# A change to a kernel

A Trainium2 kernel in Tile. Each change is traced through the code before it is run; then its result is given, and at the end why.

## The inputs

From the reference program:

~~~python
D_MODEL = 1024
BATCH = 1
SEQ = 1024
DEPTH = 1
N_MEM = 256
MIX_WIDTH = D_MODEL
POOL_WIDTH = MIX_WIDTH // 2
POOL_GROUPS = 4
POOL_GROUP_DIM = POOL_WIDTH // POOL_GROUPS
POOL_WINDOWS = (2, 4, 8, 16)
GLA_VALUE_WIDTH = MIX_WIDTH - POOL_WIDTH
GLA_KEY_WIDTH = GLA_VALUE_WIDTH // 2
GLA_HEADS = 4
GLA_DK = GLA_KEY_WIDTH // GLA_HEADS
GLA_DV = GLA_VALUE_WIDTH // GLA_HEADS
GLA_GATE_RANK = 16
GLA_GATE_NORMALIZER = 16.0
GLA_CHUNK = 64
OFF_Q = POOL_WIDTH
OFF_K = OFF_Q + GLA_KEY_WIDTH
OFF_V = OFF_K + GLA_KEY_WIDTH
OFF_G = OFF_V + GLA_VALUE_WIDTH
OFF_R = OFF_G + GLA_GATE_RANK
IN_PROJ_WIDTH = OFF_R + GLA_VALUE_WIDTH
XATTN_HEADS = 4
XATTN_HEAD_DIM = D_MODEL // XATTN_HEADS
D_FF = 2816
CONV_WIDTH = 3
EPS = 1e-6
kernel_name = 'hybrid_pool_gla_memxattn_convffn'
_drawn_inputs = setup_inputs
def setup_inputs(seed: int = 0) -> dict:
    key = jax.random.key(seed)
    ks = jax.random.split(key, 24)
    f32 = jnp.float32
    L = DEPTH
    def nrm(k, shape, scale):
        return jax.random.normal(k, shape, f32) * scale
    def gain(k, shape):
        return 1.0 + 0.05 * jax.random.normal(k, shape, f32)
    return {
        'x': jax.random.normal(ks[0], (BATCH, SEQ, D_MODEL), f32),
        'mem': jax.random.normal(ks[1], (BATCH, N_MEM, D_MODEL), f32),
        'norm_mix_w': gain(ks[2], (L, D_MODEL)),
        'w_in': nrm(ks[3], (L, D_MODEL, IN_PROJ_WIDTH), D_MODEL ** -0.5),
        'pool_w': nrm(ks[4], (L, POOL_GROUPS, POOL_GROUP_DIM, POOL_GROUP_DIM), POOL_GROUP_DIM ** -0.5),
        'pool_scale': 0.5 + 0.05 * jax.random.normal(ks[5], (L, POOL_WIDTH), f32),
        'gk_w2': nrm(ks[6], (L, GLA_GATE_RANK, GLA_KEY_WIDTH), GLA_GATE_RANK ** -0.5),
        'gk_b': nrm(ks[7], (L, GLA_KEY_WIDTH), 0.1),
        'gla_norm_w': gain(ks[8], (L, GLA_DV)),
        'w_out': nrm(ks[9], (L, MIX_WIDTH, D_MODEL), MIX_WIDTH ** -0.5),
        'norm_xattn_w': gain(ks[10], (L, D_MODEL)),
        'norm_mem_w': gain(ks[11], (L, D_MODEL)),
        'xattn_wq': nrm(ks[12], (L, D_MODEL, D_MODEL), D_MODEL ** -0.5),
        'xattn_wkv': nrm(ks[13], (L, D_MODEL, 2 * D_MODEL), D_MODEL ** -0.5),
        'xattn_wo': nrm(ks[14], (L, D_MODEL, D_MODEL), D_MODEL ** -0.5),
        'norm_ffn_w': gain(ks[15], (L, D_MODEL)),
        'ffn_w_up': nrm(ks[16], (L, D_MODEL, 2 * D_FF), D_MODEL ** -0.5),
        'ffn_conv_w': nrm(ks[17], (L, CONV_WIDTH, 2 * D_FF), CONV_WIDTH ** -0.5),
        'ffn_conv_b': nrm(ks[18], (L, 2 * D_FF), 0.01),
        'ffn_w_down': nrm(ks[19], (L, D_FF, D_MODEL), D_FF ** -0.5),
        'norm_final_w': gain(ks[20], (D_MODEL,)),
    }
def setup_inputs(seed=0):
    import zlib
    import numpy as np
    out = dict(_drawn_inputs(seed))
    spreads = {}
    factors = {'gk_b': 3.033,
     'norm_xattn_w': 8.0,
     'norm_mem_w': 7.453,
     'ffn_conv_b': 48.639,
     'norm_ffn_w': 8.0}
    for name, (base, spread) in spreads.items():
        noise = np.random.default_rng([zlib.crc32(name.encode()), seed]).standard_normal(out[name].shape)
        drawn = base * np.exp(spread * noise) if base else spread * noise
        out[name] = __import__('jax').numpy.asarray(drawn.astype(out[name].dtype))
    for name, factor in factors.items():
        out[name] = (out[name] * factor).astype(out[name].dtype)
    return out
~~~

## The kernel

This version passes the check below. Parts that the changes do not touch are left out, as marked.

~~~python
from contextlib import ExitStack
import concourse.bass as bass
import concourse.tile as tile
from concourse import mybir
from concourse.masks import make_identity
from concourse._compat import with_exitstack
F32 = mybir.dt.float32
F32R = mybir.dt.float32r
AF = mybir.ActivationFunctionType
ALU = mybir.AluOpType
AX = mybir.AxisListType
PSUM = bass.MemoryType.PSUM
P = 128
T = 1024
D = 1024
KT = D // P
TB = 512
NB = T // TB
M = 256
DFF = 2816
NF = DFF // P
EPS = 1e-6
WINDOWS = (2, 4, 8, 16)
HALO = 16
HK = KT // 2
OFF_Q, OFF_K, OFF_V, OFF_R = 512, 768, 1024, 1552
class Pair:
    def __init__(self, hi, lo):
        self.hi, self.lo = hi, lo
    def __getitem__(self, idx):
        return Pair(self.hi[idx], self.lo[idx])
@with_exitstack
def hybrid_layer(ctx: ExitStack, tc: tile.TileContext, x, mem, norm_mix_w, w_in, pool_w, pool_scale,
# ... lines 34 to 36 left out
    const = ctx.enter_context(tc.tile_pool(name="const", bufs=1))
    big = ctx.enter_context(tc.tile_pool(name="big", bufs=40))
    wts = ctx.enter_context(tc.tile_pool(name="wts", bufs=4))
    tmp = ctx.enter_context(tc.tile_pool(name="tmp", bufs=6))
    small = ctx.enter_context(tc.tile_pool(name="small", bufs=8))
    first = ExitStack()
    mixc = first.enter_context(tc.tile_pool(name="mixc", bufs=1))
    psA = ctx.enter_context(tc.tile_pool(name="psA", bufs=5, space=PSUM))
    psB = ctx.enter_context(tc.tile_pool(name="psB", bufs=3, space=PSUM))
    pin = tc.keep_in_program_order
    uid = [0]
    turn = [0]
    def nm(s):
        uid[0] += 1
        return f"{s}{uid[0]}"
    def f4(*shape):
        return big.tile([P, *shape], F32, tag="big", name=nm("f"))
    def r4(*shape):
        return big.tile([P, *shape], F32R, tag="big", name=nm("r"))
    def t2(n=528):
        return tmp.tile([P, n], F32, tag="tmp", name=nm("t"))
    def sc(n):
        return small.tile([P, n], F32, tag="small", name=nm("s"))
    def bankA():
        return psA.tile([P, 512], F32, tag="psA", name=nm("pa"))
    def bankB():
        return psB.tile([P, 512], F32, tag="psB", name=nm("pb"))
    def bankU():
        turn[0] += 1
        return (bankA if turn[0] % 8 in (0, 1, 5, 6, 7) else bankB)()
    def mm3(ps, l, r, start, stop):
        nc.tensor.matmul(ps, l.hi, r.hi, start=start, stop=False)
        nc.tensor.matmul(ps, l.hi, r.lo, start=False, stop=False)
        nc.tensor.matmul(ps, l.lo, r.hi, start=False, stop=stop)
    def split(dst, src, scale=None):
        if scale is None:
            nc.scalar.activation(dst.hi, src, AF.Copy)
            nc.vector.tensor_tensor(dst.lo, src, dst.hi.bitcast(F32), ALU.subtract)
        else:
            nc.scalar.activation(dst.hi, src, AF.Copy, scale=scale)
            nc.vector.scalar_tensor_tensor(dst.lo, src, scale, dst.hi.bitcast(F32), ALU.mult, ALU.subtract)
    def cols(src, c0):
        return chunk((src[:, c0:c0 + P].rearrange("(k p) c -> p k c", p=P), KT, P))
    def rows(src, k0, nk, c0, n, roomy=False):
        return chunk((src[k0 * P:(k0 + nk) * P, c0:c0 + n].rearrange("(k p) c -> p k c", p=P), nk, n), roomy)
    def wunit(src, a, b, roomy=False):
        if roomy:
            t = r4(2, a, b)
            w = Pair(t[:, 0], t[:, 1])
        else:
            w = Pair(wts.tile([P, a, b], F32R, tag="whi", name=nm("wh")),
                     wts.tile([P, a, b], F32R, tag="wlo", name=nm("wl")))
        ia = nc.scalar.activation(w.hi, src, AF.Copy)
        ib = nc.vector.tensor_tensor(w.lo, src, w.hi.bitcast(F32), ALU.subtract)
        if starting:
            pin(ia)
            pin(ib)
        return w
    def chunk(spec, lasting=False):
        src, a, b, roomy = *spec, early[0]
        raw = []
        def issue():
            if not raw:
                raw.append(f4(a, b) if roomy else wts.tile([P, a, b], F32, tag="wraw", bufs=2, name=nm("wr")))
                dma(raw[0], src)
        if roomy:
            issues.append(issue)
        def unit(half):
            issue()
            return wunit(raw[0][:, half * (a // 2):(half + 1) * (a // 2), :], a // 2, b, lasting)
        return [lambda: unit(0), lambda: unit(1)]
    early, issues = [False], []
    class Stream:
        AHEAD = 2
        def __init__(self):
            self.make, self.units, self.pos = [], [], 0
        def load(self, upto):
            while len(self.units) < min(upto, len(self.make)):
                self.units.append(self.make[len(self.units)]())
        def take(self, ahead=AHEAD):
            self.load(self.pos + 1 + ahead)
            w, self.units[self.pos] = self.units[self.pos], None
            self.pos += 1
            return w
    ws = Stream()
    starting, pinned = [True], [True]
    class Job:
        def __init__(self, specs, gen):
            self.specs, self.gen, self.done, self.open, self.limit = specs, gen, False, False, None
    plan = []
    def job(specs, gen):
        j = Job(specs, gen)
        for c in specs:
            ws.make.extend(c)
        plan.append(j)
        return j
    def step():
        if not plan or not plan[0].open:
            return None
        j = plan[0]
        if j.limit is not None:
            if j.limit == 0:
                return None
            j.limit -= 1
        if not hasattr(j.gen, "__next__"):
            j.gen = j.gen()
        for cost in j.gen:
            return cost
        j.done = True
        plan.pop(0)
        return 0.0
    def fill(us):
        while us > 0:
            c = step()
            if c is None:
                return
            us -= c
    def finish(j):
        while not j.done:
            plan[0].open, plan[0].limit = True, None
            step()
    def weave(chain):
        for us in chain:
            fill(us)
    def proj_feat(ps, h, n=TB):
        for k in range(KT):
            if k % 4 == 0:
                w = ws.take()
            mm3(ps, w[:, k % 4, :], h.k(k), k == 0, k == KT - 1)
            yield n * 3 / 2400
    def proj_tok(banks, feat, nk, step_k, n):
        for kc in range(0, nk, step_k // 2):
            w = ws.take()
            for i, ps in enumerate(banks):
                for kk in range(step_k // 2):
                    a = feat.k(kc + kk)
                    mm3(ps, a[:, i * P:(i + 1) * P], w[:, kk, :], kc + kk == 0, kc + kk == nk - 1)
                    yield n * 3 / 2400
    class Feat:
        def __init__(self, n, nk=KT):
            self.per = 1024 // n
            self.hi = [r4(self.per, n) for _ in range(nk // self.per)]
            self.lo = [r4(self.per, n) for _ in range(nk // self.per)]
        def k(self, k):
            return Pair(self.hi[k // self.per][:, k % self.per, :], self.lo[k // self.per][:, k % self.per, :])
        def slot(self, k):
            return Pair(self.hi[k // self.per], self.lo[k // self.per])
        def put(self, k0, nk, c0, n, src, scale=None):
            for j in range(0, nk, self.per):
                m = min(self.per, nk)
                t, o = (k0 + j) // self.per, (k0 + j) % self.per
                split(Pair(self.hi[t][:, o:o + m, c0:c0 + n], self.lo[t][:, o:o + m, c0:c0 + n]),
                      src[:, j:j + m, :], scale)
    class Parts:
        def __init__(self, n, *parts):
            self.n, self.parts = n, list(parts)
        def k(self, k):
            return self.parts[k // self.n].k(k % self.n)
        def slot(self, k):
            return self.parts[k // self.n].slot(k % self.n)
        def put(self, k0, nk, *a):
            self.parts[k0 // self.n].put(k0 % self.n, nk, *a)
    ident = const.tile([P, P], F32, name="ident")
    make_identity(nc, ident)
    halfneg = const.tile([P, 4], F32, name="halfneg")
    nc.gpsimd.memset(halfneg, -0.5)
    def dma(dst, src):
        ins = nc.sync.dma_start(out=dst, in_=src)
        if starting or pinned:
            pin(ins)
    def bcast_row(src, q=nc.gpsimd):
        w = f4(D)
        ins = q.dma_start(out=w, in_=src.partition_broadcast(P))
        if starting:
            pin(ins)
        return w
    def load_x(t):
        xt = f4(D)
        dma(xt, x[t * P:(t + 1) * P, :])
        return xt
    def inv_rms(xt, junk):
        ss, rs = sc(1), sc(1)
        nc.scalar.activation(junk, xt, AF.Square, accum_out=ss)
        nc.gpsimd.tensor_scalar(ss, ss, 1.0 / D, EPS, ALU.mult, ALU.add)
        nc.gpsimd.tensor_tensor(rs, ss, halfneg[:, 0:1], ALU.pow)
        return rs
    def normed(xt, wb):
        y = f4(D)
        nc.vector.scalar_tensor_tensor(y, xt, inv_rms(xt, y), wb, ALU.mult, ALU.mult)
        return y
    def put_T(xn, feat, c0):
        pss = []
        for q in range(2):
            ps = bankB()
            for j in range(4):
                nc.tensor.transpose(ps[:, j * P:(j + 1) * P], xn[:, (4 * q + j) * P:(4 * q + j + 1) * P], ident)
            pss.append(ps.rearrange("p (k c) -> p k c", k=4))
            feat.put(4 * q, 4, c0, P, pss[q])
        return pss
    def norm_feat(tiles, wb, feat, lead=6.0):
        ahead = normed(tiles[0](), wb)
        yield lead
        for i in range(len(tiles)):
            xn = ahead
            if i + 1 < len(tiles):
                ahead = normed(tiles[i + 1](), wb)
            put_T(xn, feat, i * P)
            yield 5.0
    hmix = [None, None]
    vv, gl, kf, qf, rr, mixs = ([None, None] for _ in range(6))
    def vg_job(b):
        def gen():
            v = vv[b] = [f4(2, 512), f4(2, 512)]
            g = gl[b] = t2(64).rearrange("p (t c) -> p t c", t=4)
            for half in range(2):
                banks = [bankA() for _ in range(4)]
                yield from proj_tok([ps[:, 0:264] for ps in banks], hmix[b], KT, 4, 264)
                for i, ps in enumerate(banks):
                    vt = v[i // 2][:, i % 2, :]
                    if half == 0:
                        nc.scalar.activation(vt[:, 0:264], ps[:, 0:264], AF.Copy)
                    else:
                        nc.vector.tensor_copy(g[:, i, :], ps[:, 248:264])
                        nc.scalar.activation(vt[:, 264:512], ps[:, 0:248], AF.Copy)
        return job([rows(w_in, kc, 4, OFF_V + half * 264, 264) for half in range(2) for kc in (0, 4)], gen)
    def feat_job(src, c0, nf, h, evac, n=TB):
        def gen():
            for f in range(nf):
                ps = bankA()
                yield from proj_feat(ps[:, 0:n], h(), n)
                evac(f, ps[:, 0:n])
        return job([cols(src, c0 + f * P) for f in range(nf)], gen)
    def kq_job(b, off, dst):
        def evac(f, ps):
            if f == 0:
                dst[b] = f4(2, TB)
            nc.scalar.activation(dst[b][:, f, :], ps, AF.Copy)
        return feat_job(w_in, off, 2, lambda: hmix[b], evac)
    def r_job(b):
        def evac(f, ps):
            if f == 0:
                rr[b] = [f4(2, TB), f4(2, TB)]
            nc.scalar.activation(rr[b][f // 2][:, f % 2, :], ps, AF.Copy)
        return feat_job(w_in, OFF_R, 4, lambda: hmix[b], evac)
    def pool_mm(b, g, pooled):
        ps = bankB()
        nc.tensor.matmul(ps, poolw[:, g, :], pooled[:, 0:TB], start=True, stop=True)
        split(mixs[b].k(g), ps, pscale(g))
    def pool_job(b):
        def gen():
            pend = None
            for g, w in enumerate(WINDOWS):
                ps = bankA()
                yield from proj_feat(ps, hmix[b])
                pt = t2()
                nc.vector.tensor_copy(pt[:, 0:HALO], phalo[:, g, :])
                nc.scalar.activation(pt[:, HALO:], ps, AF.Copy)
                if b + 1 < NB:
                    nc.vector.tensor_copy(phalo[:, g, :], pt[:, TB:])
                s, o = pt, 0
                for j in range(g + 1):
                    d = 1 << j
                    o += d
                    s2 = t2()
                    nc.vector.tensor_tensor(s2[:, o:], s[:, o:], s[:, o - d:TB + HALO - d], ALU.add)
                    s = s2
                pooled = s2 = t2()
                nc.vector.scalar_tensor_tensor(pooled[:, 0:TB], s[:, HALO:], 1.0 / w, pt[:, HALO:], ALU.mult,
                                               ALU.subtract)
                if b == 0:
                    nc.vector.tensor_tensor(pooled[:, 0:w], s[:, HALO:HALO + w], invcnt[:, 0:w], ALU.mult)
                    nc.vector.tensor_tensor(pooled[:, 0:w], pooled[:, 0:w], pt[:, HALO:HALO + w], ALU.subtract)
                if pend:
                    pool_mm(*pend)
                    yield 0.9
                pend = (b, g, pooled)
            pool_mm(*pend)
        return job([cols(w_in, g * P) for g in range(4)], gen)
    xres = [None] * 8
    tiles = [0]
    def tile_job(src, feat, b, c0):
        def gen():
            us = [ws.take(0) for _ in range(8)]
            tiles[0] = 0
            for i in range(4):
                for h in range(2):
                    ps = bankA()
                    for k in range(KT):
                        mm3(ps[:, 0:256], feat().k(k)[:, i * P:(i + 1) * P], us[4 * h + k // 2][:, k % 2, :],
                            k == 0, k == KT - 1)
                        yield 0.32
                    xr = xres[4 * b + i][:, c0 + h * 256:c0 + (h + 1) * 256]
                    nc.vector.tensor_tensor(xr, ps[:, 0:256], xr, ALU.add)
                tiles[0] = i + 1
        return job([rows(src, kc, 4, c0 + h * 256, 256, h == 1) for h in range(2) for kc in (0, 4)], gen)
    def tok_job(src, feat, b, c0, n, reload=False):
        sk = 1024 // n
        def gen():
            banks = [bankA() for _ in range(4)]
            yield from proj_tok([ps[:, 0:n] for ps in banks], feat(), KT, sk, n)
            if reload:
                for i in range(4):
                    xres[4 * b + i] = load_x(4 * b + i)
            for i in range(4):
                xr = xres[4 * b + i][:, c0:c0 + n]
                nc.vector.tensor_tensor(xr, banks[i][:, 0:n], xr, ALU.add)
        return job([rows(src, kc, sk, c0, n) for kc in range(0, KT, sk)], gen)
    att = {}
    def kmem_evac(f, ps):
        if f == 0:
            att["K"] = Feat(M)
        att["K"].put(f, 1, 0, M, ps.unsqueeze(1))
    def vmem_gen():
        V = att["V"] = [Pair(r4(D), r4(D)) for _ in range(2)]
        for half in range(2):
            banks = [bankA() for _ in range(2)]
            yield from proj_tok(banks, att["m"], KT, 2, 512)
            for i in range(2):
                split(V[i][:, half * 512:(half + 1) * 512], banks[i])
    hx, oo = [None, None], [None, None]
    def q_job(b, hd):
        def evac(f, ps):
            if f == 0:
                att["q", b, hd] = Feat(TB, 2)
            att["q", b, hd].put(f, 1, 0, TB, ps.unsqueeze(1), 0.0625)
        return feat_job(wq, hd * 256, 2, lambda: hx[b], evac)
    J = {}
# ... lines 364 to 373 left out
        for c0 in (0, 512):
# ... lines 375 to 382 left out
    def allow(*keys):
        for k in keys:
            J[k].open = True
    def load_m(i):
        mt = f4(D)
        dma(mt, mem[i * P:(i + 1) * P, :])
        return mt
# ... lines 390 to 395 left out
    for half in range(2):
# ... lines 397 to 400 left out
        rs = inv_rms(xt, y)
        for half in range(2):
# ... lines 403 to 417 left out
    tm = mixc.tile([P, 130], F32, name="tm")
# ... lines 419 to 427 left out
    invcnt = mixc.tile([P, 16], F32, name="invcnt")
    for t in range(16):
        pin(nc.gpsimd.memset(invcnt[:, t:t + 1], 1.0 / (t + 1)))
    glT = mixc.tile([17, TB], F32, name="glT")
    pin(nc.gpsimd.memset(glT, 1.0))
    qbd = mixc.tile([P, 2, 2, P], F32, name="qbd")
    pin(nc.gpsimd.memset(qbd, 0.0))
    state = mixc.tile([P, 2, P], F32, name="state")
    phalo = mixc.tile([P, 4, HALO], F32, name="phalo")
# ... lines 437 to 444 left out
    gkw = mixc.tile([17, 256], F32, name="gkw")
    pin(nc.sync.dma_start(out=gkw[0:16, :], in_=gk_w2))
    pin(nc.sync.dma_start(out=gkw[16:17, :], in_=gk_b.rearrange("(o c) -> o c", o=1)))
    poolw = mixc.tile([P, 4, P], F32, name="poolw")
    pin(nc.sync.dma_start(out=poolw, in_=pool_w.rearrange("g c d -> c g d")))
    vec = const.tile([P, 181], F32, name="vec")
    def make_vec():
        ps = bankB()
        nc.tensor.transpose(ps[:, 0:88], rows_a[0:88, :], ident[0:88, 0:88])
        nc.tensor.transpose(ps[:, 88:181], rows_b[0:93, :], ident[0:93, 0:93])
        nc.vector.tensor_copy(vec, ps[:, 0:181])
    def cw(j, f):
        return vec[:, j * 44 + f:j * 44 + f + 1]
    def cb(f):
        return vec[:, 132 + f:133 + f]
    def pscale(g):
        return vec[:, 176 + g:177 + g]
    gnw = vec[:, 180:181]
    def gla(b):
        lg = f4(4, 256)
        ps = bankB()
# ... lines 466 to 478 left out
        for ps, a in zs:
            nc.scalar.activation(a, a, AF.Exp, scale=-1.0)
        for ps, a in zs:
            nc.scalar.activation(a, a, AF.Ln, bias=1.0)
        for j, (ps, a) in enumerate(zs):
# ... lines 484 to 488 left out
        for c in range(4):
# ... lines 490 to 559 left out
            nc.vector.tensor_tensor(on3, po3, rs.unsqueeze(2).broadcast_to([P, 4, P]), ALU.mult)
            def close(on3=on3, c=c, cs=cs):
                finish(J["r", b])
                if c == 0:
                    for t in rr[b]:
                        nc.scalar.activation(t, t, AF.Silu)
                ps = bankB()
                for h in range(4):
                    nc.tensor.transpose(ps[:, h * P:(h + 1) * P], on3[:, h, :], ident)
                ps3 = ps.rearrange("p (h e) -> p h e", h=4)
                m = t2(512).rearrange("p (h e) -> p h e", h=4)
                for j in range(2):
                    nc.vector.scalar_tensor_tensor(m[:, 2 * j:2 * j + 2, :], ps3[:, 2 * j:2 * j + 2, :], gnw,
                                                   rr[b][j][:, :, cs], ALU.mult, ALU.mult)
                mixs[b].put(4, 4, c * P, P, m)
# ... lines 575 to 665 left out
    H3 = [Feat(TB)]
# ... lines 667 to 669 left out
    TT = {}
    def whole(feat, k0, c0):
        r = t2(512).rearrange("p (k c) -> p k c", k=HK)
        for j in (0, 2):
            h = feat.slot(k0 + j)[:, :, c0:c0 + P]
            pin(nc.gpsimd.tensor_tensor(r[:, j:j + 2, :], h.hi.bitcast(F32), h.lo.bitcast(F32), ALU.add))
        return r
    def less(dst, a, b):
        nc.vector.tensor_tensor(dst, a, b, ALU.subtract)
    def sums(i, b12=None, b22=None, b11=None, b21=None):
        c0 = i * P
        b11 = b11 or whole(H3[0], 0, c0)
        less(b11, b12 or whole(H3[1], 0, c0), b11)
        TT[1].put(0, HK, c0, P, b11)
        t = whole(H3[1], HK, c0) if b22 is None else t2(512).rearrange("p (k c) -> p k c", k=HK)
        less(t, t if b22 is None else b22, b11)
        TT[2].put(0, HK, c0, P, t)
        b21 = b21 or whole(H3[0], HK, c0)
        less(b21, b21, t)
        TT[4].put(0, HK, c0, P, b21)
    def sums3(i):
        c0 = i * P
        b12, b22 = whole(H3[1], 0, c0), whole(H3[1], HK, c0)
        less(b22, b22, b12)
        TT[3].put(0, HK, c0, P, b22)
    plan[0].open = True
# ... lines 696 to 702 left out
    finish(J["wo", 1, 512])
    first.close()
    wsum = ctx.enter_context(tc.tile_pool(name="wsum", bufs=2))
    def s2():
        return wsum.tile([P, 512], F32, tag="wsum", name=nm("ws"))
    late = []
    NPLAIN = 2
    FP = 2
    gs = {}
    raws = [1]
    def conv(ps, f, halo, keep):
        if keep:
            h = sc(2)
            nc.vector.tensor_copy(h, ps[:, TB - 2:TB])
        c = t2(512)
        nc.scalar.activation(c, ps, AF.Identity, bias=cb(f), scale=cw(2, f))
        nc.vector.scalar_tensor_tensor(c[:, 1:], ps[:, 0:TB - 1], cw(1, f), c[:, 1:], ALU.mult, ALU.add)
        nc.vector.scalar_tensor_tensor(c[:, 2:], ps[:, 0:TB - 2], cw(0, f), c[:, 2:], ALU.mult, ALU.add)
        if halo is not None:
            nc.vector.scalar_tensor_tensor(c[:, 0:1], halo[:, 1:2], cw(1, f), c[:, 0:1], ALU.mult, ALU.add)
            nc.vector.scalar_tensor_tensor(c[:, 0:2], halo, cw(0, f), c[:, 0:2], ALU.mult, ALU.add)
        return (c, h) if keep else (c, None)
    def swiglu(f, b, cg, cv):
        nc.scalar.activation(cg, cg, AF.Silu)
        nc.vector.tensor_tensor(cg, cg, cv, ALU.mult)
        g = r4(2, TB)
        gs[f, b] = Pair(g[:, 0, :], g[:, 1, :])
        split(gs[f, b], cg)
    def up_plain(f):
        def gen():
            u, halo, c = {}, {}, {}
            order = [(i, b) for i in range(2) for b in range(NB)]
            if f == 0:
                order = [(i, b) for b in range(NB) for i in range(2)]
            for i, b in order:
                if b == 0:
                    u[i] = [ws.take(0), ws.take(0 if f == 0 else ws.AHEAD)]
                ps = bankA() if f == 0 else bankU()
                for k in range(KT):
                    mm3(ps, u[i][k // HK][:, k % HK, :], H3[b].k(k), k == 0, k == KT - 1)
                    yield 0.65
                def close(i=i, b=b, ps=ps):
                    c[i, b], halo[i] = conv(ps, i * NF + f, halo.get(i), b == 0)
                    if (1 - i, b) in c:
                        swiglu(f, b, c[0, b], c[1, b])
                if f == 0:
                    late.append(close)
                else:
                    close()
        return job([cols(w_up, (off + f) * P) for off in (0, NF)], gen)
    def strassen_units(f):
        st = {}
        def raw(i):
            raws[0] += 1
            pool, tag, bufs = (wsum, "wraw3", 1) if raws[0] % 3 == 0 else (wts, "wraw", 2)
            t = pool.tile([P, KT, P], F32, tag=tag, bufs=bufs, name=nm("wr"))
            c0 = (i * NF + f) * P
            dma(t, w_up[:, c0:c0 + P].rearrange("(k p) c -> p k c", p=P))
            return t[:, 0:HK, :], t[:, HK:KT, :]
        def v4():
            return s2().rearrange("p (k c) -> p k c", k=HK)
        def a11():
            st[11], st[12] = raw(0)
            return wunit(st[11], HK, P)
        def n2():
            st[21], st[22] = raw(1)
            st[1], st[2] = v4(), v4()
            nc.gpsimd.tensor_tensor(st[1], st[21], st[22], ALU.add)
            nc.gpsimd.tensor_tensor(st[2], st[1], st[11], ALU.subtract)
            return wunit(st[2], HK, P)
        def n3():
            st[3] = v4()
            nc.gpsimd.tensor_tensor(st[3], st[11], st[21], ALU.subtract)
            return wunit(st[3], HK, P)
        def n4():
            nc.gpsimd.tensor_tensor(st[2], st[12], st[2], ALU.subtract)
            return wunit(st[2], HK, P)
        return [a11, n2, lambda: wunit(st[12], HK, P), lambda: wunit(st[1], HK, P), n3, n4,
                lambda: wunit(st[22], HK, P)]
    def up_strassen(f, between=None):
        fg, fv = f, NF + f
        def gen():
            def product(B):
                w, ps = ws.take(), bankU()
                for k in range(HK):
                    mm3(ps, w[:, k, :], B(k), k == 0, k == HK - 1)
                    yield 0.65
                return ps
            def add(dst, ps, other):
                nc.vector.tensor_tensor(dst, ps, other, ALU.add)
            ps = yield from product(lambda k: H3[0].k(k))
            g0, u = t2(512), t2(512)
            nc.scalar.activation(g0, ps, AF.Copy)
            ps = yield from product(lambda k: TT[2].k(k))
            add(u, ps, g0)
            ps = yield from product(lambda k: H3[0].k(HK + k))
            add(g0, ps, g0)
            cg0, hg = conv(g0, fg, None, True)
            if between:
                yield from between[1]()
            ps = yield from product(lambda k: TT[1].k(k))
            g1 = t2(512)
            add(g1, ps, u)
            ps = yield from product(lambda k: TT[3].k(k))
            v1 = t2(512)
            add(v1, ps, g1)
            add(u, ps, u)
            ps = yield from product(lambda k: H3[1].k(HK + k))
            add(g1, ps, g1)
            cg1, _ = conv(g1, fg, hg, False)
            ps = yield from product(lambda k: TT[4].k(k))
            add(u, ps, u)
            cv0, hv = conv(u, fv, None, True)
            swiglu(f, 0, cg0, cv0)
            cv1, _ = conv(v1, fv, hv, False)
            swiglu(f, 1, cg1, cv1)
        units = strassen_units(f)
        if between:
            return job([units[:3], *between[0], units[3:]], gen)
        return job([units], gen)
    def down_mm(ps, f0, t, us):
        for i, u in enumerate(us):
            g = gs[f0 + i, t // 4]
            mm3(ps, g[:, (t % 4) * P:(t % 4 + 1) * P], u[:, 0, :], i == 0, i == len(us) - 1)
            yield 0.65
    def down_norm():
        wb, y7, sq7 = bcast_row(norm_final_w), f4(D), sc(2)
        u = [ws.take(0) for _ in range(8)]
        for t in range(8):
            for half in range(2):
                hs = slice(half * 512, (half + 1) * 512)
                ps = bankU()
                yield from down_mm(ps, NF - 2 * FP, t, [u[j + 2 * half] for j in (0, 1, 4, 5)])
                xr = xres[t][:, hs]
                nc.vector.tensor_tensor(xr, ps, xr, ALU.add)
                if t == 7:
                    nc.scalar.activation(y7[:, hs], xr, AF.Square, scale=1.0 / 32, accum_out=sq7[:, half:half + 1])
                    nc.vector.tensor_tensor(xr, xr, wb[:, hs], ALU.mult)
            if t < 7:
                nc.sync.dma_start(out=out[t * P:(t + 1) * P, :], in_=normed(xres[t], wb))
        ss, rs = sc(1), sc(1)
        nc.gpsimd.tensor_scalar(ss, sq7[:, 0:1], sq7[:, 1:2], EPS, ALU.add, ALU.add)
        nc.gpsimd.tensor_tensor(rs, ss, halfneg[:, 0:1], ALU.pow)
        nc.vector.tensor_scalar(y7[:, 0:512], xres[7][:, 0:512], rs, None, ALU.mult)
        nc.scalar.activation(y7[:, 512:], xres[7][:, 512:], AF.Copy, scale=rs)
        for q, hs in ((nc.sync, slice(0, 512)), (nc.scalar, slice(512, D))):
            q.dma_start(out=out[7 * P:, hs], in_=y7[:, hs])
    def down(part):
        def gen():
            for half in range(2):
                u = [ws.take(0), ws.take()]
                for t in range(8):
                    ps = bankU()
                    yield from down_mm(ps, part * FP, t, u)
                    xr = xres[t][:, half * 512:(half + 1) * 512]
                    nc.vector.tensor_tensor(xr, ps, xr, ALU.add)
        return [rows(w_down, part * FP, FP, half * 512, 512) for half in range(2)], gen
    plain = [up_plain(f) for f in range(NPLAIN)]
    up_strassen(2, down(0))
    up_strassen(3)
    for part in range(1, NF // FP - 2):
        up_strassen(2 * part + 2)
        job(*down(part))
        up_strassen(2 * part + 3)
    for f in range(NF - 2, NF):
        up_strassen(f)
    job([rows(w_down, k0, FP, half * 512, 512, k0 == NF - FP) for k0 in (NF - 2 * FP, NF - FP) for half in range(2)],
        down_norm)
    ws.load(ws.pos + 4)
    plain[0].open = True
    fill(6.0)
    for i in (1, 2, 4):
        TT[i] = Feat(TB, HK)
    b2 = put_T(xn, H3[1], 3 * P)
    for i in range(3):
        sums(i, None, None, *(b1[i] if i < len(b1) else ()))
    sums(3, *b2)
    finish(plain[0])
    ws.load(ws.pos + 4)
    TT[3] = Feat(TB, HK)
    for i in range(4):
        sums3(i)
    for f in late:
        f()
    finish(plain[1])
    for j in list(plan):
        finish(j)
_INS = ["x", "mem", "norm_mix_w", "w_in", "pool_w", "pool_scale", "gk_w2", "gk_b", "gla_norm_w", "w_out",
        "norm_xattn_w", "norm_mem_w", "xattn_wq", "xattn_wkv", "xattn_wo", "norm_ffn_w", "ffn_w_up",
        "ffn_conv_w", "ffn_conv_b", "ffn_w_down", "norm_final_w"]
def kernel(**inputs):
# ... lines 894 to 898 left out
    for name in _INS:
# ... lines 900 to 903 left out
        args.append(nc.dram_tensor(f"in_{name}_dram", a.shape, mybir.dt.from_np(a.dtype), kind="ExternalInput").ap())
    args.append(nc.dram_tensor("out_0_dram", (T, D), F32, kind="ExternalOutput").ap())
# ... lines 906 to 910 left out
~~~

## The check

Each version is built for the chip and then run in the instruction-level simulator with its race detector on. The run must end, and the outputs must be finite and agree with the reference within bounds. A version can fail by a data race, a semaphore race, a deadlock, NaN or inf, wrong values, a read of memory that it has not written, or a refusal by the build. The simulator fills memory that was never written with NaN and refuses most reads of bytes that still belong to an earlier tile. Tile gives a tile its slot at its first write; tiles of one tag take their slots in the order in which the code first writes them, while other ready work may be reordered; a deadlock over slots is found when the kernel is built.

## Change 1, to the kernel above

~~~diff
--- before.py
+++ after.py
@@ -702,191 +702,282 @@
         xn = normed(xres[4 + i], wb_f)
     finish(J["wo", 1, 512])
     first.close()
-    wsum = ctx.enter_context(tc.tile_pool(name="wsum", bufs=2))
+    upp = ExitStack()
+    wsum = upp.enter_context(tc.tile_pool(name="wsum", bufs=2))
+    dram = ctx.enter_context(tc.tile_pool(name="dram", bufs=1, space=bass.MemoryType.DRAM))
     def s2():
         return wsum.tile([P, 512], F32, tag="wsum", name=nm("ws"))
-    late = []
-    NPLAIN = 2
-    FP = 2
-    gs = {}
+    NPRE = 4
+    KH = NF // 2
     raws = [1]
-    def conv(ps, f, halo, keep):
-        if keep:
-            h = sc(2)
-            nc.vector.tensor_copy(h, ps[:, TB - 2:TB])
-        c = t2(512)
-        nc.scalar.activation(c, ps, AF.Identity, bias=cb(f), scale=cw(2, f))
-        nc.vector.scalar_tensor_tensor(c[:, 1:], ps[:, 0:TB - 1], cw(1, f), c[:, 1:], ALU.mult, ALU.add)
-        nc.vector.scalar_tensor_tensor(c[:, 2:], ps[:, 0:TB - 2], cw(0, f), c[:, 2:], ALU.mult, ALU.add)
-        if halo is not None:
-            nc.vector.scalar_tensor_tensor(c[:, 0:1], halo[:, 1:2], cw(1, f), c[:, 0:1], ALU.mult, ALU.add)
-            nc.vector.scalar_tensor_tensor(c[:, 0:2], halo, cw(0, f), c[:, 0:2], ALU.mult, ALU.add)
-        return (c, h) if keep else (c, None)
-    def swiglu(f, b, cg, cv):
-        nc.scalar.activation(cg, cg, AF.Silu)
-        nc.vector.tensor_tensor(cg, cg, cv, ALU.mult)
-        g = r4(2, TB)
-        gs[f, b] = Pair(g[:, 0, :], g[:, 1, :])
-        split(gs[f, b], cg)
-    def up_plain(f):
-        def gen():
-            u, halo, c = {}, {}, {}
-            order = [(i, b) for i in range(2) for b in range(NB)]
-            if f == 0:
-                order = [(i, b) for b in range(NB) for i in range(2)]
-            for i, b in order:
-                if b == 0:
-                    u[i] = [ws.take(0), ws.take(0 if f == 0 else ws.AHEAD)]
-                ps = bankA() if f == 0 else bankU()
-                for k in range(KT):
-                    mm3(ps, u[i][k // HK][:, k % HK, :], H3[b].k(k), k == 0, k == KT - 1)
-                    yield 0.65
-                def close(i=i, b=b, ps=ps):
-                    c[i, b], halo[i] = conv(ps, i * NF + f, halo.get(i), b == 0)
-                    if (1 - i, b) in c:
-                        swiglu(f, b, c[0, b], c[1, b])
-                if f == 0:
-                    late.append(close)
-                else:
-                    close()
-        return job([cols(w_up, (off + f) * P) for off in (0, NF)], gen)
-    def strassen_units(f):
+    G = [dram.tile([P, 2, TB], F32, name=f"gd{f}", tag=f"gd{f}") for f in range(NF)]
+    XS = [dram.tile([P, D], F32, name=f"xd{t}", tag=f"xd{t}") for t in range(8)]
+    def add(dst, a, b):
+        nc.vector.tensor_tensor(dst, a, b, ALU.add)
+    def padd(dst, a, b):
+        nc.gpsimd.tensor_tensor(dst, a, b, ALU.add)
+    def copy(dst, src):
+        nc.scalar.activation(dst, src, AF.Copy)
+    def mm3c(ps, l, r, start, stop):
+        kw = dict(skip_group_check=True)
+        nc.tensor.matmul(ps, l.hi, r.hi, start=start, stop=False, **kw)
+        nc.tensor.matmul(ps, l.hi, r.lo, start=False, stop=False, **kw)
+        nc.tensor.matmul(ps, l.lo, r.hi, start=False, stop=stop, **kw)
+    def product(ps, B, fresh):
+        w = ws.take()
+        for k in range(HK):
+            mm3c(ps, w[:, k, :], B(k), fresh and k == 0, k == HK - 1)
+            yield 0.7
+    def b11(k):
+        return H3[0].k(k)
+    def b21(k):
+        return H3[0].k(HK + k)
+    def b22(k):
+        return H3[1].k(HK + k)
+    def raw_up(f, i):
+        raws[0] += 1
+        pool, tag, bufs = (wsum, "wraw3", 1) if raws[0] % 3 == 0 else (wts, "wraw", 2)
+        t = pool.tile([P, KT, P], F32, tag=tag, bufs=bufs, name=nm("wr"))
+        c0 = (i * NF + f) * P
+        dma(t, w_up[:, c0:c0 + P].rearrange("(k p) c -> p k c", p=P))
+        return t[:, 0:HK, :], t[:, HK:KT, :]
+    def up_units(f, part):
         st = {}
-        def raw(i):
-            raws[0] += 1
-            pool, tag, bufs = (wsum, "wraw3", 1) if raws[0] % 3 == 0 else (wts, "wraw", 2)
-            t = pool.tile([P, KT, P], F32, tag=tag, bufs=bufs, name=nm("wr"))
-            c0 = (i * NF + f) * P
-            dma(t, w_up[:, c0:c0 + P].rearrange("(k p) c -> p k c", p=P))
-            return t[:, 0:HK, :], t[:, HK:KT, :]
         def v4():
             return s2().rearrange("p (k c) -> p k c", k=HK)
-        def a11():
-            st[11], st[12] = raw(0)
+        def u1():
+            st[11], st[12] = raw_up(f, 0)
             return wunit(st[11], HK, P)
-        def n2():
-            st[21], st[22] = raw(1)
+        def u6():
+            if 11 not in st:
+                st[11], st[12] = raw_up(f, 0)
+            st[21], st[22] = raw_up(f, 1)
             st[1], st[2] = v4(), v4()
-            nc.gpsimd.tensor_tensor(st[1], st[21], st[22], ALU.add)
+            padd(st[1], st[21], st[22])
             nc.gpsimd.tensor_tensor(st[2], st[1], st[11], ALU.subtract)
             return wunit(st[2], HK, P)
-        def n3():
+        def u7():
             st[3] = v4()
             nc.gpsimd.tensor_tensor(st[3], st[11], st[21], ALU.subtract)
             return wunit(st[3], HK, P)
-        def n4():
+        def u3():
             nc.gpsimd.tensor_tensor(st[2], st[12], st[2], ALU.subtract)
             return wunit(st[2], HK, P)
-        return [a11, n2, lambda: wunit(st[12], HK, P), lambda: wunit(st[1], HK, P), n3, n4,
-                lambda: wunit(st[22], HK, P)]
-    def up_strassen(f, between=None):
-        fg, fv = f, NF + f
+        head = [u1, lambda: wunit(st[12], HK, P)]
+        tail = [u6, lambda: wunit(st[1], HK, P), u7, u3, lambda: wunit(st[22], HK, P)]
+        return {"pre": head, "post": tail, "all": head + tail}[part]
+    begun = {}
+    def up_pre(f):
         def gen():
-            def product(B):
-                w, ps = ws.take(), bankU()
-                for k in range(HK):
-                    mm3(ps, w[:, k, :], B(k), k == 0, k == HK - 1)
-                    yield 0.65
-                return ps
-            def add(dst, ps, other):
-                nc.vector.tensor_tensor(dst, ps, other, ALU.add)
-            ps = yield from product(lambda k: H3[0].k(k))
-            g0, u = t2(512), t2(512)
-            nc.scalar.activation(g0, ps, AF.Copy)
-            ps = yield from product(lambda k: TT[2].k(k))
-            add(u, ps, g0)
-            ps = yield from product(lambda k: H3[0].k(HK + k))
-            add(g0, ps, g0)
-            cg0, hg = conv(g0, fg, None, True)
-            if between:
-                yield from between[1]()
-            ps = yield from product(lambda k: TT[1].k(k))
-            g1 = t2(512)
-            add(g1, ps, u)
-            ps = yield from product(lambda k: TT[3].k(k))
-            v1 = t2(512)
-            add(v1, ps, g1)
-            add(u, ps, u)
-            ps = yield from product(lambda k: H3[1].k(HK + k))
-            add(g1, ps, g1)
-            cg1, _ = conv(g1, fg, hg, False)
-            ps = yield from product(lambda k: TT[4].k(k))
-            add(u, ps, u)
-            cv0, hv = conv(u, fv, None, True)
-            swiglu(f, 0, cg0, cv0)
-            cv1, _ = conv(v1, fv, hv, False)
-            swiglu(f, 1, cg1, cv1)
-        units = strassen_units(f)
-        if between:
-            return job([units[:3], *between[0], units[3:]], gen)
-        return job([units], gen)
-    def down_mm(ps, f0, t, us):
-        for i, u in enumerate(us):
-            g = gs[f0 + i, t // 4]
-            mm3(ps, g[:, (t % 4) * P:(t % 4 + 1) * P], u[:, 0, :], i == 0, i == len(us) - 1)
-            yield 0.65
-    def down_norm():
-        wb, y7, sq7 = bcast_row(norm_final_w), f4(D), sc(2)
-        u = [ws.take(0) for _ in range(8)]
-        for t in range(8):
-            for half in range(2):
-                hs = slice(half * 512, (half + 1) * 512)
-                ps = bankU()
-                yield from down_mm(ps, NF - 2 * FP, t, [u[j + 2 * half] for j in (0, 1, 4, 5)])
-                xr = xres[t][:, hs]
-                nc.vector.tensor_tensor(xr, ps, xr, ALU.add)
-                if t == 7:
-                    nc.scalar.activation(y7[:, hs], xr, AF.Square, scale=1.0 / 32, accum_out=sq7[:, half:half + 1])
-                    nc.vector.tensor_tensor(xr, xr, wb[:, hs], ALU.mult)
-            if t < 7:
-                nc.sync.dma_start(out=out[t * P:(t + 1) * P, :], in_=normed(xres[t], wb))
-        ss, rs = sc(1), sc(1)
-        nc.gpsimd.tensor_scalar(ss, sq7[:, 0:1], sq7[:, 1:2], EPS, ALU.add, ALU.add)
-        nc.gpsimd.tensor_tensor(rs, ss, halfneg[:, 0:1], ALU.pow)
-        nc.vector.tensor_scalar(y7[:, 0:512], xres[7][:, 0:512], rs, None, ALU.mult)
-        nc.scalar.activation(y7[:, 512:], xres[7][:, 512:], AF.Copy, scale=rs)
-        for q, hs in ((nc.sync, slice(0, 512)), (nc.scalar, slice(512, D))):
-            q.dma_start(out=out[7 * P:, hs], in_=y7[:, hs])
-    def down(part):
+            ps = bankU()
+            yield from product(ps, b11, True)
+            sa, ug = f4(2, TB), f4(2, TB)
+            copy(sa[:, 0, :], ps)
+            yield from product(ps, b21, False)
+            copy(ug[:, 0, :], ps)
+            begun[f] = sa, ug
+        return job([up_units(f, "pre")], gen)
+    def conv(u, f):
+        c = f4(2, TB)
+        u, v = (t.rearrange("p b t -> p (b t)") for t in (u, c))
+        nc.scalar.activation(v, u, AF.Identity, bias=cb(f), scale=cw(2, f))
+        nc.vector.scalar_tensor_tensor(v[:, 1:], u[:, 0:T - 1], cw(1, f), v[:, 1:], ALU.mult, ALU.add)
+        nc.vector.scalar_tensor_tensor(v[:, 2:], u[:, 0:T - 2], cw(0, f), v[:, 2:], ALU.mult, ALU.add)
+        return c
+    def up(f):
+        pre = f < NPRE
         def gen():
-            for half in range(2):
-                u = [ws.take(0), ws.take()]
-                for t in range(8):
-                    ps = bankU()
-                    yield from down_mm(ps, part * FP, t, u)
-                    xr = xres[t][:, half * 512:(half + 1) * 512]
-                    nc.vector.tensor_tensor(xr, ps, xr, ALU.add)
-        return [rows(w_down, part * FP, FP, half * 512, 512) for half in range(2)], gen
-    plain = [up_plain(f) for f in range(NPLAIN)]
-    up_strassen(2, down(0))
-    up_strassen(3)
-    for part in range(1, NF // FP - 2):
-        up_strassen(2 * part + 2)
-        job(*down(part))
-        up_strassen(2 * part + 3)
-    for f in range(NF - 2, NF):
-        up_strassen(f)
-    job([rows(w_down, k0, FP, half * 512, 512, k0 == NF - FP) for k0 in (NF - 2 * FP, NF - FP) for half in range(2)],
-        down_norm)
+            x = bankU()
+            if pre:
+                sa, ug = begun.pop(f)
+            else:
+                yield from product(x, b11, True)
+                sa, ug = f4(2, TB), f4(2, TB)
+                copy(sa[:, 0, :], x)
+                z = bankU()
+                yield from product(z, b21, True)
+                add(ug[:, 0, :], z, sa[:, 0, :])
+            def out(dst):
+                if pre:
+                    add(dst, x, sa[:, 0, :])
+                else:
+                    copy(dst, x)
+            yield from product(x, lambda k: TT[2].k(k), pre)
+            out(sa[:, 1, :])
+            y = bankU()
+            yield from product(y, lambda k: TT[1].k(k), True)
+            sb, uv = f4(2, TB), f4(2, TB)
+            copy(sb[:, 1, :], y)
+            yield from product(x, lambda k: TT[3].k(k), False)
+            out(sb[:, 0, :])
+            padd(uv[:, 1, :], sb[:, 0, :], sb[:, 1, :])
+            yield from product(y, b22, False)
+            add(ug[:, 1, :], y, sa[:, 1, :])
+            cg = conv(ug, f)
+            yield from product(x, lambda k: TT[4].k(k), False)
+            out(uv[:, 0, :])
+            cv = conv(uv, NF + f)
+            nc.scalar.activation(cg, cg, AF.Silu)
+            nc.vector.tensor_tensor(cg, cg, cv, ALU.mult)
+            dma(G[f], cg)
+        return job([up_units(f, "post" if pre else "all")], gen)
+    def down():
+        R = [None] * 8
+        a1, a2, xs = [None] * KH, [None] * KH, [None] * KH
+        wd = w_down.rearrange("(h k p) c -> k p h c", h=2, p=P)
+        def wpair(k, c0):
+            t = wts.tile([P, 2, 512], F32, tag="wraw", bufs=2, name=nm("wr"))
+            dma(t, wd[k, :, :, c0:c0 + 512])
+            return t[:, 0, :], t[:, 1, :]
+        def wrow(k, h):
+            t = wts.tile([P, 2, 512], F32, tag="wraw", bufs=2, name=nm("wr"))
+            dma(t, wd[k, :, h, :].rearrange("p (a c) -> p a c", a=2))
+            return t[:, 0, :], t[:, 1, :]
+        def unit(src):
+            w = Pair(wts.tile([P, 512], F32R, tag="whi", name=nm("wh")),
+                     wts.tile([P, 512], F32R, tag="wlo", name=nm("wl")))
+            split(w, src)
+            return w
+        def half():
+            return dsum.tile([P, 512], F32, tag="dsum", name=nm("ds"))
+        def psub(dst, a, b):
+            nc.gpsimd.tensor_tensor(dst, a, b, ALU.subtract)
+        def load(k):
+            a1[k], a2[k] = f4(2, TB), f4(2, TB)
+            dma(a1[k], G[k])
+            dma(a2[k], G[KH + k])
+        def banks():
+            return [bankU() for _ in range(4)]
+        def run(ps, a, b, fresh, k):
+            for t in range(4):
+                mm3c(ps[t], a[:, t * P:(t + 1) * P], b, fresh and k == 0, k == KH - 1)
+                yield 0.7
+        def units12(k):
+            load(k)
+            b11, b21 = wpair(k, 0)
+            return unit(a1[k][:, 0, :]), unit(b11), unit(a2[k][:, 0, :]), unit(b21)
+        def units65(k):
+            g1, g2 = a1[k], a2[k]
+            b11, b12 = wrow(k, 0)
+            b22 = wpair22(k)
+            x = xs[k // 2][:, k % 2, :] if k % 2 else None
+            if x is None:
+                xs[k // 2] = f4(2, TB)
+                x = xs[k // 2][:, 0, :]
+            padd(x, g1[:, 1, :], g2[:, 1, :])
+            less(g1[:, 1, :], g1[:, 0, :], g1[:, 1, :])
+            less(g1[:, 0, :], x, g1[:, 0, :])
+            t1, t2_ = half(), half()
+            psub(t1, b12, b11)
+            psub(t2_, b22, t1)
+            return unit(g1[:, 0, :]), unit(t2_), unit(x), unit(t1)
+        def wpair22(k):
+            t = half()
+            dma(t, wd[k, :, 1, 512:1024])
+            return t
+        def units3(k):
+            g1, g2 = a1[k], a2[k]
+            less(g2[:, 0, :], g2[:, 0, :], g1[:, 0, :])
+            return unit(g2[:, 0, :]), unit(wpair22(k))
+        def units7(k):
+            g1 = a1[k]
+            b12, b22 = wpair(k, 512)
+            psub(g1[:, 0, :], b22, b12)
+            return unit(g1[:, 1, :]), unit(g1[:, 0, :])
+        def units4(k):
+            g1, g2 = a1[k], a2[k]
+            b11, b21 = wpair(k, 0)
+            t = half()
+            psub(t, b21, b11)
+            psub(t, t, g1[:, 0, :])
+            return unit(g2[:, 1, :]), unit(t)
+        feed = [lambda k=k, u=u: u(k) for u in (units12, units65, units3, units7, units4) for k in range(KH)]
+        ready = []
+        pos = [0]
+        def take(ahead):
+            while len(ready) < min(len(feed), pos[0] + 1 + ahead):
+                ready.append(feed[len(ready)]())
+            u, ready[pos[0]] = ready[pos[0]], None
+            pos[0] += 1
+            return u
+        def gen():
+            wb = bcast_row(norm_final_w)
+            X, Z = banks(), banks()
+            for k in range(KH):
+                a, b, c, d = take(0 if k == KH - 1 else 1)
+                yield from run(X, a, b, True, k)
+                yield from run(Z, c, d, True, k)
+            for t in range(8):
+                R[t] = f4(D)
+                dma(R[t], XS[t])
+            s1 = []
+            for t in range(4):
+                s1.append(t2(512))
+                copy(s1[t], X[t])
+                add(R[t][:, 0:512], Z[t], R[t][:, 0:512])
+                padd(R[t][:, 0:512], s1[t], R[t][:, 0:512])
+            Y = banks()
+            for k in range(KH):
+                a, b, c, d = take(1)
+                yield from run(X, a, b, False, k)
+                yield from run(Y, c, d, True, k)
+            for t in range(4):
+                s = t2(512)
+                copy(s, X[t])
+                padd(R[t][:, 512:], s, R[t][:, 512:])
+                s = t2(512)
+                copy(s, Y[t])
+                padd(R[4 + t][:, 512:], s, R[4 + t][:, 512:])
+            for k in range(KH):
+                a, b = take(2)
+                yield from run(Y, a, b, False, k)
+            for t in range(4):
+                add(R[t][:, 512:], Y[t], R[t][:, 512:])
+                nc.sync.dma_start(out=out[t * P:(t + 1) * P, :], in_=normed(R[t], wb))
+            for k in range(KH):
+                a, b = take(2)
+                yield from run(X, a, b, False, k)
+            for t in range(4):
+                s = t2(512)
+                copy(s, X[t])
+                padd(R[4 + t][:, 512:], s, R[4 + t][:, 512:])
+            for k in range(KH):
+                a, b = take(2)
+                yield from run(X, a, b, False, k)
+            for t in range(4):
+                r = R[4 + t]
+                add(r[:, 0:512], X[t], r[:, 0:512])
+                nc.sync.dma_start(out=out[(4 + t) * P:(5 + t) * P, :], in_=normed(r, wb))
+        return gen
+    for f in range(NPRE):
+        up_pre(f)
+    for f in range(NF):
+        up(f)
     ws.load(ws.pos + 4)
-    plain[0].open = True
+    plan[0].open = True
     fill(6.0)
     for i in (1, 2, 4):
         TT[i] = Feat(TB, HK)
     b2 = put_T(xn, H3[1], 3 * P)
+    for t in range(8):
+        dma(XS[t], xres[t])
+        xres[t] = None
     for i in range(3):
         sums(i, None, None, *(b1[i] if i < len(b1) else ()))
+        plan[0].open = True
+        fill(3.0)
     sums(3, *b2)
-    finish(plain[0])
-    ws.load(ws.pos + 4)
+    plan[0].open = True
+    fill(6.0)
     TT[3] = Feat(TB, HK)
     for i in range(4):
         sums3(i)
-    for f in late:
-        f()
-    finish(plain[1])
     for j in list(plan):
         finish(j)
+    upp.close()
+    dsum = ctx.enter_context(tc.tile_pool(name="dsum", bufs=4))
+    J["down"] = job([], down())
+    finish(J["down"])
 _INS = ["x", "mem", "norm_mix_w", "w_in", "pool_w", "pool_scale", "gk_w2", "gk_b", "gla_norm_w", "w_out",
         "norm_xattn_w", "norm_mem_w", "xattn_wq", "xattn_wkv", "xattn_wo", "norm_ffn_w", "ffn_w_up",
         "ffn_conv_w", "ffn_conv_b", "ffn_w_down", "norm_final_w"]
~~~

### Trace

1. The hunk, in order.
 - `wsum` moves to the ExitStack `upp`, and a DRAM pool gives `G` (22 tiles of [128,2,512]) and `XS` (8 tiles of [128,1024]).
 - `late`, `up_plain`, `swiglu`, `down_mm`, `down_norm` and the old `down` go. `mm3c`, `product`, `up_units`, `up_pre`, a new `conv` and `up` arrive, with PSUM sums carried across products.
 - The new `down` uses tags `wraw`, `whi`, `wlo`, `dsum` and `big`, and PSUM groups `X`, `Z`, `Y` of four `bankU()` banks each.
 - The tail stores `xres` to `XS`, interleaves `up_pre` with `sums`, closes `upp`, opens `dsum` and runs `down`.

2. Up algebra. `sums` gives TT1 = B12−B11, TT2 = B22−TT1, TT4 = B21−TT2; `sums3` gives TT3 = B22−B12. Units come as A11, A12, S2 = A21+A22−A11, S1 = A21+A22, S3 = A11−A21, S4 = A12−S2, A22. For f ≥ 4: x = A11·B11, z = A12·B21, and `add(ug[:, 0, :], z, sa[:, 0, :])` is gate, block 0. Then x gains S2·TT2 (U2) and S3·TT3 (U3), y = S1·TT1, and `uv[:, 1, :]` = U3 + P5. y gains S4·B22 and `ug[:, 1, :]` = y + U2. x gains A22·TT4, which is U3 − P4. All four blocks are right. For f < 4, x starts at S2·TT2 and `out` adds the saved A11·B11. Right too.

3. Does adding into a bank after it was read work? `start` is true only when `fresh and k == 0`. The Trainium skill's PSUM page says that a matmul without `first_mm` adds where the bit is set, and that engine reads leave the bits alone. Every tile fills one bank (512 fp32), so no neighbour's start clears the bits. Closed.

4. Conv across 1024 tokens: `v[:, 1:]` from `u[:, 0:T - 1]` and `v[:, 2:]` from `u[:, 0:T - 2]` on a [128,1024] view, with token 511 next to 512. This replaces the halo. Operands are in SBUF. Closed.

5. Raw weight slots: three in effect, by `raws[0] % 3`. One f loads two; load n needs load n−3, which belongs to an earlier f. `wsum` tag: `st[3]` takes the slot of `st[1]`, last read by the S1 unit just before. No cycle.

6. `big` has 40 slots. H3 takes 16 (if H3[1] in the left-out lines is full size), TT 16. `fill(6.0)` runs all of `up_pre(0)` (8 yields of 0.7). The fills inside the `sums` loop finish `up_pre(1)` and start `up_pre(2)`, and the last fill finishes it. So `sa`, `ug` hold 6 tiles, then 8 with `up_pre(3)`, and the `xres` tiles go free once stored. After `sums3` B12's 4 tiles are free: 28 + 8 + `sb`, `uv`, `cg`, `cv` = 40. Later f's wait only for earlier work. In `down`: 22 for a1 and a2, 6 for xs, 8 for R, 1 for wb, 37, plus the `y` of `normed`. It fits.

7. `xres[t] = None` after the store: `R[t]` is reloaded from `XS[t]`, written by `dma(XS[t], xres[t])`. `G[f]` is written by `dma(G[f], cg)` for all 22 before `down` starts. No unwritten read.

8. Space: `wsum` held 2×2 KiB + 4 KiB = 8 KiB; `dsum` holds 4×2 KiB = 8 KiB after `upp.close()`. Same size.

9. PSUM in `up`: x, z, y are asked for and first written in the same order, and each is finished within its own f. No cycle there.

10. PSUM in `down`. `X, Z = banks(), banks()` makes eight `bankU()` calls. `bankU` gives psA for `turn % 8 in (0, 1, 5, 6, 7)` and psB for 2, 3, 4: any eight calls in a row are 5 of psA and 3 of psB, exactly the pools (`bufs=5`, `bufs=3`). So X and Z fit, with every bank taken.

11. Then `Y = banks()`, four more calls. Is Z's release enough for Y? X must survive, since `run(X, a, b, False, k)` follows in the units65, units7 and units4 phases. Y's turns are X's turns plus 8, so Y asks for the same pool mix as X. Let X have a banks of psA and b of psB, a + b = 4. X and Y together need 2a ≤ 5 and 2b ≤ 3, so a ≤ 2 and b ≤ 1, which sum to at most 3. No starting turn satisfies it.

12. Concrete count, if nothing before used `bankU`: pre 4, then 4×2 and 18×3, making 66. X has turns 67–70, residues 3,4,5,6: B,B,A,A. Z has 7,0,1,2: A,A,A,B. Y has 3,4,5,6: B,B,A,A. Z frees one psB bank, which Y[0] takes. Y[1] needs a psB bank while X[0], X[1] and Y[0] hold all three. A different start shifts the residues and step 11 still holds.

13. Can reordering end X first and so free Y[1]? X's last reads come after units4, so X must run through units65 for all 11 k. Each k gives four units, a, b for X and c, d for Y, and `whi`/`wlo` have 4 slots each. The matmul into Y[1] at k = 0 reads c and d, so both slots stay held. Units of k = 1 come in order: a and b take the slots freed by X's k = 0 run, and c must wait for a slot. When X's k = 1 run frees two, c and d of k = 1 take them. All four slots are then held for Y[1]: c, d of k = 0 and c, d of k = 1. The a of k = 2 finds none. X stops after k = 1, and Y[1] waits for X.

14. Can Y[1] get a slot from elsewhere? `bankA` and `bankB` draw from fixed pools, and every other PSUM tile is finished by then. Only X and Y hold banks. The cycle is closed: Y[1] waits for X's bank, X's next weights wait for `whi` slots, and those wait for Y[1].

15. Remaining places. `take` with `ahead` 1 writes the units of k+1 before the matmuls of k, eight against four slots; the matmuls of k do not need them, so this alone waits without a cycle. GpSimd operands (`padd`, `psub`) are all SBUF; the PSUM reads go through `copy` and `add` on ScalarE and VectorE, as the PSUM page of the Trainium skill requires.

16. Weighing. The up phase, the DRAM round trip and the space close. The bank shortage of steps 10 to 14 holds for every value of the turn counter and on every order, and a slot cycle is found at the build, before any value is computed. A build refusal over an unseen keyword such as `skip_group_check` is only possible. The forecast is a deadlock over PSUM slots at the first writes of Y.

Verdict before the run: it deadlocks (chance of passing: 4 in 100).

### Result

The version deadlocked.

~~~text
DeadlockException: Deadlock detected!
Tile pb1958_10158 (needed by I-10231, InstMatmult from kernel.py::723) is waiting for a slot of tag 'psB' of pool 'psB' (bufs=3); all of that tag's slots are held by pb1816_9611, pb1817_9612, pb1957_10157.
Tile wh1991_10252 (needed by I-10254, InstActivation from kernel.py::73) is waiting for a slot of tag 'whi' of pool 'wts' (bufs=4); all of that tag's slots are held by wh1970_10181, wh1972_10185, wh1982_10208, wh1984_10212.
Tile ds2002_10300 (needed by I-10302, InstTensorTensor from kernel.py::844) is waiting for a slot of tag 'dsum' of pool 'dsum' (bufs=4); all of that tag's slots are held by ds1989_10248, ds1990_10249, ds2000_10294, ds2001_10299.
Tile wr2036_10446 (needed by I-10447, InstDMACopy from kernel.py::204) is waiting for a slot of tag 'wraw' of pool 'wts' (bufs=2); all of that tag's slots are held by wr2011_10343, wr2024_10395.
If the tiles on a line above must be live at the same time, raise bufs= for their tag or give some of them another tag.
  line 997, in kernel: with tile.TileContext(nc) as tc:
~~~

## Trying a fix

Steps 11 to 14 found it. `pb1958_10158` is Y[1]; X[0], X[1] and Y[0] (`pb1816_9611`, `pb1817_9612`, `pb1957_10157`) hold psB. Fixed pools are needed: X four psA, Z and Y each one psA and three psB. The `whi`, `dsum` and `wraw` lines follow.

~~~diff
--- before.py
+++ after.py
@@ -848,5 +848,5 @@
             dma(a2[k], G[KH + k])
         def banks():
-            return [bankU() for _ in range(4)]
+            return [bankA(), bankB(), bankB(), bankB()]
         def run(ps, a, b, fresh, k):
             for t in range(4):
@@ -903,5 +903,5 @@
         def gen():
             wb = bcast_row(norm_final_w)
-            X, Z = banks(), banks()
+            X, Z = [bankA() for _ in range(4)], banks()
             for k in range(KH):
                 a, b, c, d = take(0 if k == KH - 1 else 1)
~~~

X and Z fill exactly 5 + 3 banks, and Y asks for Z's mix, freed once Z is added into R. Those adds need only R loads issued before the first units65. Weight units then drain in order through `whi`, `dsum` and `wraw`; `big` stays within 40. No space is added. What remains is a race or a value fault in the DRAM round trip or the carried sums, which the build stop hid. Chance of passing: 85 in 100.

The patched version passed the check.

The run confirms that X and Y fit together once X takes four `psA` banks and Y the mix of Z; the race and value faults left open in the forecast did not appear, though the patched version was not run on a chip. The patch cures the fault for the check. It adds no wait beyond the slots and keeps the carried sums; it gives up only the `bankU` rotation in `down`. Fixed pools are one way and not the only one, as the try has it: by the same count, four further turns of `bankU` before `Y` would give Y the mix of Z and would fit too.

## Why change 1 failed

A pool's slots must cover all of its tiles that must be live together, and `bankU` chooses the pool by turn number, not by what is live. A shortage of slots alone is only a wait; here it closed into a cycle, because the weight units held for Y[1] kept X from reaching its last product. That rule comes from the code's slot counts and is stated by the build's message. Before the change, each `bankU` tile was read out right after its own products, so no group of banks stayed live while the next was asked for.

On a chip. The build stops while the instructions are being ordered, so no program exists and nothing reaches a chip.

The trace in hindsight. No deciding step failed: steps 10 to 14 hold. The message bears out step 12's count, by which X starts with two psB banks, and the four `whi` holders that step 13 derived. Step 5 is wrong for f < 4: such an f loads three times, once in `up_pre` and twice in `up`, and the load three back can belong to the `up_pre` of a later f. It always belongs to an earlier job, so its conclusion that there is no cycle stands. Step 6 rested on left-out lines for the size of H3[1]; they are not printed, but the message names no wait for a slot of `big`, and the patched version passed. The doubt over `skip_group_check` in step 16 is settled: the waiting matmul, `kernel.py::723`, is in `mm3c`, so the keyword was accepted. The algebra and the DRAM round trip, which the build stop had left untested, held in the passing run. No second fault appeared.

To carry over. When a change keeps accumulators live across phases and takes banks from a fixed rotation, count the slots of each tag that the old and new groups hold together at every starting turn, then check whether the weight slots let the older group finish first.
